# A change to a kernel

A Trainium2 kernel in Tile for eight cores. Each change is traced through the code before it is run; then its result is given, and at the end why.

## The inputs

From the reference program:

~~~python
D_MODEL = 1024
BATCH = 1
SEQ = 256
DEPTH = 2
HGRN_HEADS = 8
HGRN_EXPAND = 128
HGRN_VDIM = 128
HGRN_KEY_WIDTH = HGRN_HEADS * HGRN_EXPAND
HGRN_VAL_WIDTH = HGRN_HEADS * HGRN_VDIM
HGRN_SCALE = HGRN_EXPAND ** -0.5
CHUNK = 64
F_MIN = 1e-6
CONV_CH = D_MODEL
CONV_K = 3
D_FF = 2816
N_EXPERTS = 8
TOP_K = 2
EPS = 1e-6
N_DENSE = (DEPTH + 1) // 2
N_MOE = DEPTH // 2
IN_SPLITS = (HGRN_KEY_WIDTH, HGRN_KEY_WIDTH, HGRN_VAL_WIDTH, HGRN_VAL_WIDTH,
             CONV_CH, CONV_CH, CONV_CH, D_MODEL, D_MODEL)
IN_WIDTH = sum(IN_SPLITS)
kernel_name = "hgrn2_shortconv_gated_merge_moe"
_drawn_inputs = setup_float32
def setup_float32(seed: int = 0) -> dict:
    key = jax.random.key(0)
    ks = jax.random.split(key, 20)
    nrm = lambda k, shape, fan_in: jax.random.normal(k, shape, jnp.float32) * (fan_in ** -0.5)
    gain = lambda k, shape: 1.0 + 0.05 * jax.random.normal(k, shape, jnp.float32)
    return {
        "x": jax.random.normal(ks[0], (BATCH, SEQ, D_MODEL), jnp.float32),
        "w_in": nrm(ks[1], (DEPTH, D_MODEL, IN_WIDTH), D_MODEL),
        "lower_bounds": 0.1 * jax.random.normal(ks[2], (DEPTH, HGRN_KEY_WIDTH), jnp.float32),
        "hgrn_norm_w": gain(ks[3], (DEPTH, HGRN_VDIM)),
        "conv_w": nrm(ks[4], (DEPTH, CONV_K, CONV_CH), CONV_K),
        "w_proj_hgrn": nrm(ks[5], (DEPTH, HGRN_VAL_WIDTH, D_MODEL), HGRN_VAL_WIDTH),
        "w_proj_conv": nrm(ks[6], (DEPTH, CONV_CH, D_MODEL), CONV_CH),
        "w_out": nrm(ks[7], (DEPTH, D_MODEL, D_MODEL), D_MODEL),
        "norm_mix": gain(ks[8], (DEPTH, D_MODEL)),
        "norm_ffn": gain(ks[9], (DEPTH, D_MODEL)),
        "dense_w1": nrm(ks[10], (N_DENSE, D_MODEL, D_FF), D_MODEL),
        "dense_w3": nrm(ks[11], (N_DENSE, D_MODEL, D_FF), D_MODEL),
        "dense_w2": nrm(ks[12], (N_DENSE, D_FF, D_MODEL), D_FF),
        "router_w": nrm(ks[13], (N_MOE, D_MODEL, N_EXPERTS), D_MODEL),
        "expert_w1": nrm(ks[14], (N_MOE, N_EXPERTS, D_MODEL, D_FF), D_MODEL),
        "expert_w3": nrm(ks[15], (N_MOE, N_EXPERTS, D_MODEL, D_FF), D_MODEL),
        "expert_w2": nrm(ks[16], (N_MOE, N_EXPERTS, D_FF, D_MODEL), D_FF),
        "final_norm": gain(ks[17], (D_MODEL,)),
    }
def setup_float32(seed=0):
    import zlib
    import numpy as np
    out = dict(_drawn_inputs(seed))
    spreads = {}
    factors = {'lower_bounds': 4.987}
    for name, (base, spread) in spreads.items():
        noise = np.random.default_rng([zlib.crc32(name.encode()), seed]).standard_normal(out[name].shape)
        drawn = base * np.exp(spread * noise) if base else spread * noise
        out[name] = __import__('jax').numpy.asarray(drawn.astype(out[name].dtype))
    for name, factor in factors.items():
        out[name] = (out[name] * factor).astype(out[name].dtype)
    return out
def setup_inputs():
    return {k: jnp.asarray(v).astype(jnp.bfloat16) for k, v in setup_float32(0).items()}
~~~

## The kernel

This version passes the check below. Parts that the changes do not touch are left out, as marked.

~~~python
import math
import numpy as np
import concourse.bass as bass
from concourse import mybir
BF = mybir.dt.bfloat16
F32 = mybir.dt.float32
H = mybir.dt.float16
AF = mybir.ActivationFunctionType
ALU = mybir.AluOpType
GROUPS = [list(range(8))]
T = 256
EPS = 1e-6
SCALE = 128 ** -0.5
EMAX = 1e17
# ... lines 15 to 17 left out
def input_shard_spec():
    c = ("core_a", "core_b", "hbm")
    return {
        "lower_bounds": (None, c),
        "conv_w": (None, None, c),
# ... lines 23 to 28 left out
        "dense_w2": (None, c, None),
        "expert_w1": (None, c, None, None),
        "expert_w3": (None, c, None, None),
        "expert_w2": (None, c, None, None),
# ... lines 33 to 53 left out
def kernel(tc, ins, outs):
# ... lines 55 to 66 left out
    ctx = [
        tc.sbuf_pool(name="const", bufs=1),
        tc.sbuf_pool(name="wts", bufs=1),
        tc.sbuf_pool(name="act", bufs=1),
        tc.psum_pool(name="psum", bufs=8),
    ]
    cp, wp, ap, pp = [c.__enter__() for c in ctx]
    def ps(shape, dtype=F32):
        return pp.tile(shape, dtype, name="ps", tag="ps")
    def big(name, dtype=H, shape=(128, 8, 256)):
        return ap.tile(list(shape), dtype, name=name, tag="b4", bufs=3)
    def t1(name, dtype=F32):
        return ap.tile([128, 256], dtype, name=name, tag="t1", bufs=8)
    xt = big("xt", BF, (128, 2, 1024))
    xsrc = ins["x"][0].rearrange("(k p) c -> p k c", p=128)
    cst = cp.tile([64, 128], BF, name="cst")
    nc.vector.memset(cst[:], 0.0)
    cc_ = cp.tile([128, NC_], H, name="cc_")
# ... lines 85 to 100 stand in the diff
    def wtile():
        return wp.tile([128, 2048], BF, name="w", tag="w", bufs=NRING)
    def q_mixer(l):
        wv = ins["w_in"][l].rearrange("(k p) (g c) -> p k g c", p=128, g=9)
        srcs = {g: wv[:, :, g, bass.ds(pid * 128, 128)] for g in range(9)}
# ... lines 106 to 120 stand in the diff
            for k0, n in ((0, 4), (4, 4)):
                def go(nm=nm, src=src, k0=k0, n=n):
                    t = wtile()
# ... lines 124 to 140 stand in the diff
            for n in ("expert_w1", "expert_w3"):
                def go(j=j, n=n):
# ... lines 143 to 155 stand in the diff
    q_mixer(1)
    q_experts()
    def behind(i, *gates, kind=None):
        for g in gates:
            tc.add_manual_dep(i.ins, g.ins.name,
# ... lines 161 to 176 stand in the diff
    nc.sync.dma_start(out=ohh[:], in_=cdram[bass.ds(pid, 1), 0:8].to_broadcast([128, 8]))
    fwb = cp.tile([128, 128], BF, name="fwb")
# ... lines 179 to 185 stand in the diff
    dmask = cc_[0:64, O_DM:O_DM + 256].rearrange("p (c s) -> p c s", c=4)
    idb = cp.tile([128, 128], BF, name="idb")
    nc.vector.tensor_copy(idb[:], idh)
# ... lines 189 to 196 stand in the diff
    onef = cp.tile([128, 128], F32, name="onef")
    nc.vector.memset(onef[:], 1.0)
    onesb = cp.tile([128, 128], BF, name="onesb")
    nc.vector.memset(onesb[:], 1.0)
    epsb = cp.tile([128, 1], F32, name="epsb")
    nc.vector.memset(epsb[:], EPS)
    lnsc = cp.tile([128, 1], F32, name="lnsc")
    nc.vector.memset(lnsc[:], math.log(SCALE))
    kk = cp.tile([128, 4, 8, 64], BF, name="kk")
    nc.gpsimd.memset(kk[:], 0.0)
    vp = cp.tile([128, 258], H, name="vp")
    nc.gpsimd.memset(vp[:, 0:2], 0.0)
    hT0 = big("hT0")
    ssq = ap.tile([128, 2], F32, name="ssq")
    junk = big("junk", BF, (128, 2, 1024))
    for tb in range(2):
        nc.scalar.activation(junk[:, tb], xt[:, tb], AF.Square, accum_out=ssq[:, tb:tb + 1])
    pts = []
    for h in range(2):
        pt = ps([128, 4, 256], BF)
        for tb in range(2):
            for k in range(4):
                nc.tensor.transpose(pt[:, k, tb * 128:(tb + 1) * 128],
                                    xt[:, tb, (h * 4 + k) * 128:(h * 4 + k + 1) * 128], idb[:])
        pts.append(pt)
# ... lines 222 to 242 stand in the diff
        behind(nc.vector.tensor_sub(lbd[:], lbb[:, 0], lbb[:, 1]), gate)
        nc.vector.tensor_scalar_min(lbd[:], lbd[:], 80.0)
        nc.scalar.activation(lbd[:], lbd[:], AF.Exp)
        nc.scalar.activation(lbd[:], lbd[:], AF.Ln, bias=1.0)
        nc.scalar.activation(lb_b[:], lbd[:], AF.Exp, scale=-1.0)
# ... lines 248 to 254 stand in the diff
            d = cp.tile([128, 128], H, name=f"cdg{l}{j}")
            nc.gpsimd.tensor_scalar_mul(d[:], idh, cw[:, 42 + 3 * l + j:43 + 3 * l + j])
            cdiag[l, j] = d
    conv_diags(0)
    RW = 148
    class Exchange:
        def __init__(self, *names):
            self.buf = {n: ap.tile([128, 8, RW if n[0] == "x" else 128], F32, name=n, tag="rx_" + n, bufs=1) for n in names}
            self.names = names
            self.cm = tc.collective(replica_groups=GROUPS, shared_outs=[b[:] for b in self.buf.values()], sems=len(names))
            self.c = self.cm.__enter__()
        def send(self, name, src, w, **pattern):
            g = self.buf[name][:, :, 0:w]
            sem = self.c.sems[self.names.index(name)]
            n = self.c.remote_dma_broadcast_einops(g, src, remote_sem=sem, **pattern)
            self.c.wait_inc(sem, n, acquire=[self.buf[name][:]])
            return g
        def ag(self, name, src, w):
            return self.send(name, src, w, repeat="R p f -> S p R f")
        def a2a(self, name, src, w):
            return self.send(name, src, w, rearrange="R p S f -> S p R f")
        def close(self):
            self.cm.__exit__(None, None, None)
# ... lines 278 to 302 stand in the diff
        nc.vector.tensor_scalar_mul(m[:, 0:128].bitcast(H), x_own[:], cw[:, wcol:wcol + 1])
        xsq = ap.tile([128, 256], BF, name="xsq")
# ... lines 305 to 319 stand in the diff
        def tproj(g):
            p = ps([128, 2, 128])
            for tb in range(2):
                for k in range(8):
                    nc.tensor.matmul(p[:, tb], lhsT=hT[:, k, tb * 128:(tb + 1) * 128], rhs=wt[l, g][:, k, :],
                                     start=(tb == 0 and k == 0), stop=(tb == 1 and k == 7))
            return p
        two = lambda t: t[:].rearrange("p (b s) -> p b s", b=2)
        c48 = lambda t: t[:].rearrange("p (c b s) -> p c b s", c=4, s=8)
        pf = tproj(1)
# ... lines 330 to 335 stand in the diff
        nc.scalar.activation(Lf[:], ef[:], AF.Ln, bias=1.0)
        sgf = ap.tile([128, 2, 128], F32, name="sgf")
        logf = ap.tile([128, 2, 128], F32, name="logf")
        if l == 0:
            nc.vector.tensor_scalar(logf[:], Lf[:], -1.0, math.log(1e-6), ALU.mult, ALU.max)
            nc.scalar.activation(sgf[:], Lf[:], AF.Exp, scale=-1.0)
        else:
            nc.scalar.activation(sgf[:], Lf[:], AF.Exp, scale=-1.0)
            ff = ap.tile([128, 2, 128], F32, name="ff", tag="t1", bufs=8)
            nc.vector.tensor_mul(ff[:], sgf[:], omlb_b[:].unsqueeze(1).to_broadcast([128, 2, 128]))
            nc.vector.tensor_add(ff[:], ff[:], lb_b[:].unsqueeze(1).to_broadcast([128, 2, 128]))
            nc.vector.tensor_scalar_max(ff[:], ff[:], 1e-6)
            nc.scalar.activation(logf[:], ff[:], AF.Ln)
        lh = ap.tile([128, 2, 128], H, name="lh")
# ... lines 350 to 359 stand in the diff
        pE = ps([128, 2, 256])
        for i, part in enumerate((lh, ll)):
            for tb in range(2):
                nc.tensor.matmul(pE[:, tb, 0:128 + 2 * NE], lhsT=part[:, tb], rhs=Eh,
                                 start=(i == 0 and tb == 0), stop=(i == 1 and tb == 1))
        kt = ap.tile([128, 2, 128], H, name="kt")
        nc.vector.tensor_scalar(kt[:], sgf[:], -1.0, 1.0, ALU.mult, ALU.add)
        if l == 1:
            nc.vector.tensor_mul(kt[:], kt[:], omlb_h[:].unsqueeze(1).to_broadcast([128, 2, 128]))
# ... lines 369 to 374 stand in the diff
        el = ap.tile([128, 4], F32, name="el")
        nc.vector.tensor_scalar_min(eq[:], eq[:], EMAX)
        nc.scalar.activation(eN[:], pE[:, :, 0:128], AF.Exp, scale=-1.0)
        nc.scalar.activation(eq[:], eq[:], AF.Ln, bias=1.0)
        nc.scalar.activation(ge[:].rearrange("p (b c) n -> p b (c n)", b=2), pE[:, :, 128:128 + 2 * NE], AF.Exp)
        nc.scalar.activation(eq[:], eq[:], AF.Exp, scale=-1.0)
        gate_e = nc.scalar.activation(eP[:], pE[:, :, 0:128], AF.Exp, bias=lnsc[:])
        nc.scalar.activation(el[:].rearrange("p (b c) -> p b c", b=2),
                             pE[:, :, 128:128 + 2 * NE].rearrange("p b (c n) -> p b c n", c=2)[:, :, :, 52], AF.Exp)
        kd = ap.tile([128, 256], BF, name="kd")
        qd = ap.tile([128, 256], BF, name="qd")
        q1 = ap.tile([128, 256], BF, name="q1")
        kS = ap.tile([128, 256], BF, name="kS")
        qs = ap.tile([128, 256], BF, name="qs")
        nc.vector.tensor_mul(two(kd), eN[:], pkt[:])
# ... lines 390 to 399 stand in the diff
            eng.tensor_mul(kk[:, :, i, 0:8 * i].rearrange("p c (j s) -> p c j s", s=8), kd4[:, :, 0:i, :],
                           ge[:, :, OFF[i]:OFF[i] + i].unsqueeze(3).to_broadcast([128, 4, i, 8]))
        for i in (1, 2):
            block_keys(nc.gpsimd, i)
        nc.gpsimd.tensor_mul(c48(kS), c48(kd), gbc(44))
        for i in (7, 6):
            block_keys(nc.vector, i)
        nc.vector.tensor_mul(two(qd), eP[:], pqt[:])
        nc.vector.tensor_mul(c48(q1), c48(qd), gbc(28))
# ... lines 409 to 451 stand in the diff
        Sf = ap.tile([128, 2, 128], F32, name="Sf")
        Sb = ap.tile([128, 3, 128], H, name="Sb")
        nc.scalar.copy(Sf[:, 0], pD[:, 0])
# ... lines 455 to 460 stand in the diff
                             start=(c == 0), stop=False)
        for c in range(4):
            nc.tensor.matmul(pO[:, c * 64:(c + 1) * 64], lhsT=V[:, c, :], rhs=scA[:, c, :],
                             start=False, stop=False)
        ut = t1("ut")
        nc.vector.tensor_mul(ut[:], pu[:], r2[:])
        nc.vector.tensor_mul(vp[:, 2:258], ut[:], pb[:])
# ... lines 468 to 488 stand in the diff
        o2 = ap.tile([128, 256], BF, name="o2")
# ... lines 490 to 495 stand in the diff
        nc.vector.tensor_mul(on[:], pO[:], sgw[:])
        om = ap.tile([128, 128], F32, name="om")
# ... lines 498 to 503 stand in the diff
            nc.vector.tensor_mul(zm[:, i * 256:(i + 1) * 256], p[:], rb[:])
        nc.scalar.activation(zm[:], zm[:], AF.Exp, scale=-1.0)
        nc.vector.tensor_scalar_min(zm[:], zm[:], EMAX)
        nc.scalar.activation(zm[:], zm[:], AF.Ln, bias=1.0)
        nc.scalar.activation(zm[:], zm[:], AF.Exp, scale=-1.0)
        pyb = mm8(wt[l, "w_proj_conv"], ccg)
# ... lines 510 to 531 stand in the diff
        n = 128 if fb < 2 else 96
        pab = []
        for nm in ("dense_w1", "dense_w3"):
            p = ps([128, 256])
            for k in range(8):
                nc.tensor.matmul(p[0:n], lhsT=wt[nm, k][:, fb * 128:fb * 128 + n], rhs=hT[:, k, 0:256],
                                 start=(k == 0), stop=(k == 7))
            pab.append(p)
        if fb == 0:
            rb = bc_rstd(rs)
        za = t1("za")
        nc.vector.tensor_mul(za[0:n], pab[0][0:n], rb[0:n])
        sl = t1("sl")
        last = nc.scalar.activation(sl[0:n], za[0:n], AF.Silu)
        nc.vector.tensor_mul(gf[0:n, fb], sl[0:n], pab[1][0:n])
    exp_table(last)
    ys = ap.tile([128, 8, 128], F32, name="ys", tag="b4", bufs=3)
    for dp in range(4):
        p = ps([128, 2, 256])
        for i in range(2):
# ... lines 552 to 558 stand in the diff
            nc.scalar.copy(ysv, p[:])
        else:
# ... lines 561 to 566 stand in the diff
    yo = t1("yo")
    nc.vector.tensor_mul(yo[:], py[:], rb[:])
    nc.vector.tensor_add(x_own[:], x_own[:], yo[:])
    hT, ss, gate = send_x(ex, "xb", 53)
    ex.close()
    release(8, gate)
    ex = Exchange("ccg", "og", "mg", "xa", "yr", "xc")
    mixer(1, hT, ss, ex)
    MW = 148
# ... lines 576 to 605 stand in the diff
    xkf = xk.rearrange("p r (b c) -> p r b c", b=2)
    ls = ap.tile([128, 2, 9], F32, name="ls")
    gate = nc.vector.tensor_reduce(ls[:], xkf[:, :, :, 64:73].rearrange("p r b c -> p b c r"), mybir.AxisListType.X, ALU.add)
    release(40, gate)
    rt = ap.tile([128, 2], F32, name="rt")
    act_rstd(rt[:].unsqueeze(2), ls[:, :, 8:9], 1024)
    m8 = ap.tile([128, 2, 8], F32, name="m8")
    for tb in range(2):
        nc.vector.max(m8[:, tb], ls[:, tb, 0:8])
    lmul = ap.tile([128, 2, 8], F32, name="lmul")
    nc.vector.tensor_mul(lmul[:], ls[:, :, 0:8], oneh[:].unsqueeze(1).to_broadcast([128, 2, 8]))
    gw = ap.tile([128, 8, 2], F32, name="gw")
    lo = gw[:, 0]
    nc.vector.tensor_reduce(lo, lmul[:], mybir.AxisListType.X, ALU.add)
# ... lines 620 to 634 stand in the diff
    nc.tensor.matmul(ppos[:, 1:2], lhsT=trih, rhs=selh[:, 1:2], start=False, stop=False)
    nc.tensor.matmul(ppos[:, 2:3], lhsT=onesh[:], rhs=selh[:, 0:1], start=False, stop=False)
    nc.tensor.matmul(ppos[:, 2:3], lhsT=onesh[:], rhs=selh[:, 1:2], start=False, stop=True)
    pos = ap.tile([128, 4], F32, name="pos")
    nc.vector.tensor_copy(pos[:, 0:3], ppos[:, 0:3])
    cnt = ap.tile([128, 2], mybir.dt.int32, name="cnt")
    nc.vector.tensor_scalar_max(cnt[:, 0:1], pos[:, 2:3], 64.0)
    n1 = nc.tensor.value_load(cnt[0:1, 0:1], min_val=64, max_val=256)
    r1 = nc.tensor.shape_register(0)
    mv = nc.tensor.move_shape([r1], [[(1, n1)]])
# ... lines 645 to 666 stand in the diff
        pt = pab[fb % 3]
        for w_i, nm in enumerate(("expert_w1", "expert_w3")):
            for k in range(8):
                after_mv(nc.tensor.matmul(dyn(pt[:, w_i]), lhsT=wt[nm, j][:, k, s_i * 128:(s_i + 1) * 128],
                                          rhs=dyn(he[:, k]), start=(k == 0 and w_i == 0), stop=(k == 7 and w_i == 1)))
        sl = t1("sl")
        i = nc.scalar.activation(sl[:], pt[:, 0], AF.Silu)
        ges[fb] = ap.tile([128, 256], BF, name="ge_", tag="ge_", bufs=4)
        nc.vector.tensor_mul(ges[fb][:], sl[:], pt[:, 1])
        return i
    def down(fb):
        j, s_i = divmod(fb, 2)
        for d in range(8):
            after_mv(nc.tensor.matmul(dyn(acc[d // 2][:, d % 2]), lhsT=wt["expert_w2", j][:, s_i, d * 128:(d + 1) * 128],
                                      rhs=dyn(ges[fb][:]), start=(fb == 0 and d % 2 == 0), stop=(fb == 21 and d % 2 == 1)))
    LAG = 2
    for fb in range(22):
        last = up(fb)
        if fb == 1:
            acc += [zeroed() for _ in range(2)]
        if fb == 4:
            for tb in range(2):
                nc.vector.tensor_scalar(Sg[:, tb], iot, pos[:, tb:tb + 1], gw[:, 5, tb:tb + 1], ALU.is_equal, ALU.mult)
            pst = ps([128, 2, 256], H)
            for tb in range(2):
                for sb_ in range(2):
                    nc.tensor.transpose(pst[:, sb_, tb * 128:(tb + 1) * 128], Sg[:, tb, sb_ * 128:(sb_ + 1) * 128], idh)
            SgT = ap.tile([128, 2, 256], H, name="SgT")
            nc.vector.tensor_copy(SgT[:], pst[:])
        if fb >= LAG:
            down(fb - LAG)
    exp_table(last)
    for fb in range(22 - LAG, 22):
        down(fb)
    yT = big("yT")
    yb = big("yb", H, (128, 2, 1024))
    for i in range(4):
        if i % 2:
            nc.scalar.copy(yT[:, 2 * i:2 * i + 2], acc[i][:])
        else:
            nc.vector.tensor_copy(yT[:, 2 * i:2 * i + 2], acc[i][:])
        pyt = ps([128, 2, 256], H)
        for h in range(2):
            for sb_ in range(2):
                nc.tensor.transpose(pyt[:, sb_, h * 128:(h + 1) * 128], yT[:, 2 * i + h, sb_ * 128:(sb_ + 1) * 128], idh)
        if i % 2:
            nc.vector.tensor_copy(yb[:, :, i * 256:(i + 1) * 256], pyt[:])
        else:
            nc.scalar.copy(yb[:, :, i * 256:(i + 1) * 256], pyt[:])
    ys = ap.tile([128, 8, 128], F32, name="ys", tag="b4", bufs=3)
    for dp in range(4):
        p = ps([128, 2, 256])
# ... lines 719 to 731 stand in the diff
            nc.tensor.matmul(pfin[:, tb], lhsT=yr[:, r, tb * 128:(tb + 1) * 128], rhs=idh,
                             start=(r == 0 and tb == 0), stop=(r == 7 and tb == 1))
    fin = ap.tile([128, 2, 128], F32, name="fin")
    nc.vector.tensor_add(fin[:], x1t[:], pfin[:])
# ... lines 736 to 739 left out
    for tb in range(2):
        nc.scalar.activation(fsq[:, tb], fin[:, tb], AF.Square, accum_out=m2f[:, tb, 64:65])
    nc.vector.tensor_mul(msg2[:, :, 0:128], fin[:], fwb[:].unsqueeze(1).to_broadcast([128, 2, 128]))
    xf = ex.ag("xc", m2f[:].rearrange("p b c -> p (b c)"), 132)
    ex.close()
    xf4 = xf.bitcast(H).rearrange("p r (b c) -> p r b c", b=2)
    xff = xf.rearrange("p r (b c) -> p r b c", b=2)
    fs = ap.tile([128, 2, 1], F32, name="fs")
    nc.vector.tensor_reduce(fs[:], xff[:, :, :, 64:65].rearrange("p r b c -> p b c r"), mybir.AxisListType.X, ALU.add)
    rf = ap.tile([128, 2], F32, name="rf")
# ... lines 750 to 756 stand in the diff
~~~

## The check

Each version is built for the chip and then run in the instruction-level simulator with its race detector on. The run must end, and the outputs must be finite and agree with the reference within bounds. A version can fail by a data race, a semaphore race, a deadlock, NaN or inf, wrong values, a read of memory that it has not written, or a refusal by the build. The simulator fills memory that was never written with NaN and refuses most reads of bytes that still belong to an earlier tile. Tile gives a tile its slot at its first write; tiles of one tag take their slots in the order in which the code first writes them, while other ready work may be reordered; a deadlock over slots is found when the kernel is built.

## Change 1, to the kernel above

~~~diff
--- before.py
+++ after.py
@@ -85,16 +85,16 @@
     for tb in range(2):
         nc.scalar.dma_start(out=xt[:, tb], in_=xsrc[:, tb])
     nc.scalar.dma_start(out=cc_[:], in_=cdram[:])
-    nc.scalar.dma_start(out=cst[0:16, :], in_=ins["norm_mix"].rearrange("l (k p) -> (l k) p", p=128))
-    nc.scalar.dma_start(out=cst[40:42, :], in_=ins["hgrn_norm_w"][:, :])
-    nc.scalar.dma_start(out=cst[42:48, :], in_=ins["conv_w"].rearrange("l j c -> (l j) c"))
-    nc.scalar.dma_start(out=cst[48:50, :], in_=ins["lower_bounds"][:, :])
     nc.scalar.preload_act_table_set("natural_log_exp_and_others")
+    nc.sync.dma_start(out=cst[0:16, :], in_=ins["norm_mix"].rearrange("l (k p) -> (l k) p", p=128))
+    nc.sync.dma_start(out=cst[40:42, :], in_=ins["hgrn_norm_w"][:, :])
+    nc.sync.dma_start(out=cst[42:48, :], in_=ins["conv_w"].rearrange("l j c -> (l j) c"))
     pid = nc.sync.partition_id()
     xo_t = ap.tile([128, 2, 128], BF, name="xo_t")
+    cst2 = cp.tile([4, 128], BF, name="cst2")
     def own_loads():
-        nc.sync.dma_start(out=cst[50:52, :], in_=ins["norm_ffn"][:, bass.ds(pid * 128, 128)])
-        nc.sync.dma_start(out=cst[52:54, :], in_=ins["norm_mix"][:, bass.ds(pid * 128, 128)])
+        nc.sync.dma_start(out=cst2[0:2, :], in_=ins["norm_ffn"][:, bass.ds(pid * 128, 128)])
+        nc.sync.dma_start(out=cst2[2:4, :], in_=ins["norm_mix"][:, bass.ds(pid * 128, 128)])
         nc.sync.dma_start(out=xo_t[:], in_=xsrc[:, :, bass.ds(pid * 128, 128)])
     wt = {}
     queue = []
@@ -106,15 +106,14 @@
         for n in ("w_proj_conv", "w_proj_hgrn", "w_out"):
             srcs[n] = ins[n][l].rearrange("(k p) c -> p k c", p=128)
         for a, b in ((1, 0), (2, 6), (4, 5), (3, 7), (8, "w_proj_conv"), ("w_proj_hgrn", "w_out")):
-            def go(a=a, b=b):
-                t = wtile()
-                r = []
-                for i, n in enumerate((a, b)):
-                    v = t[:, i * 1024:(i + 1) * 1024].rearrange("p (k c) -> p k c", k=8)
-                    r.append(nc.sync.dma_start(out=v, in_=srcs[n]))
-                    wt[l, n] = v
-                return r
-            queue.append(go)
+            def go(a=a, b=b, t=[]):
+                t.append(wtile())
+                wt[l, a] = t[0][:, 0:1024].rearrange("p (k c) -> p k c", k=8)
+                return nc.sync.dma_start(out=wt[l, a], in_=srcs[a])
+            def go2(b=b, t=go.__defaults__[2]):
+                wt[l, b] = t[0][:, 1024:2048].rearrange("p (k c) -> p k c", k=8)
+                return nc.sync.dma_start(out=wt[l, b], in_=srcs[b])
+            queue.extend([go, go2])
     def q_dense():
         for nm in ("dense_w1", "dense_w3"):
             src = ins[nm][0].rearrange("(k p) c -> p k c", p=128)
@@ -124,17 +123,17 @@
                     v = t[:, 0:n * 352].rearrange("p (k c) -> p k c", k=n)
                     for k in range(n):
                         wt[nm, k0 + k] = v[:, k, :]
-                    return [nc.sync.dma_start(out=v, in_=src[:, k0:k0 + n])]
+                    return nc.sync.dma_start(out=v, in_=src[:, k0:k0 + n])
                 queue.append(go)
         def go_a():
             t = wtile()
             v = t[:].rearrange("p (k c) -> p k c", k=2)
             wt["dense_w2", 0], wt["dense_w2", 1] = v[:, 0], v[:, 1]
-            return [nc.sync.dma_start(out=v, in_=ins["dense_w2"][0, 0:256].rearrange("(k p) c -> p k c", p=128))]
+            return nc.sync.dma_start(out=v, in_=ins["dense_w2"][0, 0:256].rearrange("(k p) c -> p k c", p=128))
         def go_b():
             t = wtile()
             wt["dense_w2", 2] = t[:, 0:1024]
-            return [nc.sync.dma_start(out=t[0:96, 0:1024], in_=ins["dense_w2"][0, 256:352])]
+            return nc.sync.dma_start(out=t[0:96, 0:1024], in_=ins["dense_w2"][0, 256:352])
         queue.extend([go_a, go_b])
     def q_experts():
         for j in range(11):
@@ -143,13 +142,13 @@
                     t = wtile()
                     v = t[:].rearrange("p (k c) -> p k c", k=8)
                     wt[n, j] = v
-                    return [nc.sync.dma_start(out=v, in_=ins[n][0, 0].rearrange("(k p) c -> p k c", p=128)[:, :, j * 256:(j + 1) * 256])]
+                    return nc.sync.dma_start(out=v, in_=ins[n][0, 0].rearrange("(k p) c -> p k c", p=128)[:, :, j * 256:(j + 1) * 256])
                 queue.append(go)
             def go2(j=j):
                 t = wtile()
                 v = t[:].rearrange("p (k c) -> p k c", k=2)
                 wt["expert_w2", j] = v
-                return [nc.sync.dma_start(out=v, in_=ins["expert_w2"][0, 0, j * 256:(j + 1) * 256, :].rearrange("(k p) c -> p k c", p=128))]
+                return nc.sync.dma_start(out=v, in_=ins["expert_w2"][0, 0, j * 256:(j + 1) * 256, :].rearrange("(k p) c -> p k c", p=128))
             queue.append(go2)
     q_mixer(0)
     q_dense()
@@ -161,16 +160,23 @@
                               mybir.DependencyInfo(kind or mybir.DependencyClass.Sync, mybir.DependencyReason.DATA),
                               reason="order")
         return i
+    NOSYNC = mybir.DependencyClass.NoSync
     def exp_table(gate):
-        behind(nc.scalar.preload_act_table_set("natural_log_exp_and_others"), gate, kind=mybir.DependencyClass.NoSync)
+        behind(nc.scalar.preload_act_table_set("natural_log_exp_and_others"), gate, kind=NOSYNC)
+    def silu_table(gate):
+        behind(nc.scalar.preload_act_table_set("silu_and_others"), gate, kind=NOSYNC)
+    def keep_warm(n, prev):
+        t = ps([128, 512])
+        for _ in range(n):
+            behind(nc.tensor.matmul(t[:], lhsT=onesb[:], rhs=warm[:], start=True, stop=True), prev, kind=NOSYNC)
     def release(n, gate=None):
         for _ in range(min(n, len(queue))):
             d = queue.pop(0)()
             if gate is not None:
-                behind(d[0], gate)
+                behind(d, gate)
                 gate = None
+    release(4)
     own_loads()
-    release(2)
     rw = cp.tile([128, 8], BF, name="rw")
     nc.sync.dma_start(out=rw[:], in_=ins["router_w"][0])
     ohh = cp.tile([128, 8], H, name="ohh")
@@ -179,7 +185,7 @@
     nc.sync.dma_start(out=fwb[:], in_=ins["final_norm"][bass.ds(pid * 128, 128)].unsqueeze(0).to_broadcast([128, 128]))
     lbb = cp.tile([128, 2, 128], BF, name="lbb")
     nc.sync.dma_start(out=lbb[:], in_=ins["lower_bounds"][:, :].unsqueeze(0).to_broadcast([128, 2, 128]))
-    release(10)
+    release(14)
     idh = cc_[:, 0:128]
     trih = cc_[:, O_TRI:O_TRI + 128]
     iot = cc_[:, O_IO:O_IO + 256]
@@ -189,8 +195,9 @@
     idf = cp.tile([128, 128], F32, name="idf")
     nc.vector.tensor_copy(idf[:], idh)
     Eh = cc_[:, O_E:O_E + 128 + 2 * NE]
-    zrow = cp.tile([1, 512], BF, name="zrow")
-    nc.vector.memset(zrow[:], 0.0)
+    warm = cp.tile([128, 512], BF, name="warm")
+    nc.vector.memset(warm[:], 0.0)
+    zrow = warm[0:1, :]
     oneh = cp.tile([128, 8], F32, name="oneh")
     onesh = cp.tile([128, 128], H, name="onesh")
     nc.vector.memset(onesh[:], 1.0)
@@ -222,21 +229,25 @@
     pc = ps([128, 64], BF)
     nc.tensor.transpose(pc[:, 0:64], cst[0:64, :], idb[0:64, 0:64])
     cw = cp.tile([128, 64], F32, name="cw")
-    nc.vector.tensor_copy(cw[:], pc[:])
+    nc.vector.tensor_copy(cw[:, 0:50], pc[:, 0:50])
     for k in range(8):
-        if k % 4 < 2:
+        if k in (2, 5, 7):
+            nc.scalar.mul(hT0[:, k], pts[k // 4][:, k % 4], cw[:, k:k + 1])
+        else:
             nc.vector.tensor_scalar_mul(hT0[:, k], pts[k // 4][:, k % 4], cw[:, k:k + 1])
-        else:
-            nc.scalar.mul(hT0[:, k], pts[k // 4][:, k % 4], cw[:, k:k + 1])
-    po = ps([128, 256], BF)
-    for tb in range(2):
-        nc.tensor.transpose(po[:, tb * 128:(tb + 1) * 128], xo_t[:, tb, :], idb[:])
     x_own = ap.tile([128, 256], F32, name="x_own")
-    nc.scalar.copy(x_own[:], po[:])
+    def own_x():
+        po = ps([128, 256], BF)
+        for tb in range(2):
+            nc.tensor.transpose(po[:, tb * 128:(tb + 1) * 128], xo_t[:, tb, :], idb[:])
+        nc.vector.tensor_copy(x_own[:], po[:])
+        pc2 = ps([128, 4], BF)
+        nc.tensor.transpose(pc2[:], cst2[:], idb[0:4, 0:4])
+        nc.vector.tensor_copy(cw[:, 50:54], pc2[:])
     def late_constants(gate):
         behind(nc.vector.tensor_copy(oneh[:], ohh[:]), gate)
-        rwn = cp.tile([128, 8], F32, name="rwn")
-        nc.vector.tensor_scalar_mul(rwn[:], rw[:], cw[:, 51:52])
+        rwh = cp.tile([128, 8], H, name="rwh")
+        nc.vector.tensor_copy(rwh[:], rw[:])
         lbd = cp.tile([128, 128], F32, name="lbd")
         lb_b = cp.tile([128, 128], F32, name="lb_b")
         omlb_b = cp.tile([128, 128], F32, name="omlb_b")
@@ -248,7 +259,7 @@
         nc.vector.tensor_scalar(omlb_b[:], lb_b[:], -1.0, 1.0, ALU.mult, ALU.add)
         omlb_h = cp.tile([128, 128], H, name="omlb_h")
         nc.vector.tensor_copy(omlb_h[:], omlb_b[:])
-        return rwn, lb_b, omlb_b, omlb_h
+        return rwh, lb_b, omlb_b, omlb_h
     cdiag = {}
     def conv_diags(l):
         for j in range(3):
@@ -278,25 +289,34 @@
     def act_rstd(dst, src, n):
         lnt = ap.tile(list(dst.shape), F32, name="lnt", tag="lnt", bufs=2)
         nc.scalar.activation(lnt[:], src, AF.Ln, bias=epsb[:], scale=1.0 / n)
-        nc.scalar.activation(dst, lnt[:], AF.Exp, scale=-0.5)
+        return nc.scalar.activation(dst, lnt[:], AF.Exp, scale=-0.5)
+    rs_exp = []
     def token_rstd(ss):
         rs = ap.tile([128, 2], F32, name="rs")
-        act_rstd(rs[:], ss, 1024)
+        rs_exp.append(act_rstd(rs[:], ss, 1024))
         return rs
     def bc_rstd(rs):
-        dg = ap.tile([128, 2, 128], F32, name="dg", tag="t1", bufs=8)
+        rh = ap.tile([128, 2], H, name="rh")
+        rl = ap.tile([128, 2], F32, name="rl")
+        nc.vector.tensor_copy(rh[:], rs[:])
+        nc.vector.tensor_sub(rl[:], rs[:], rh[:])
+        dg = ap.tile([128, 2, 2, 128], H, name="dg", tag="t1", bufs=8)
         prs = ps([128, 256])
         for tb in range(2):
-            nc.vector.tensor_scalar_mul(dg[:, tb], idf[:], rs[:, tb:tb + 1])
-        for tb in range(2):
-            nc.tensor.matmul(prs[:, tb * 128:(tb + 1) * 128], lhsT=onef[:], rhs=dg[:, tb], start=(tb == 0), stop=(tb == 1))
+            nc.vector.tensor_scalar_mul(dg[:, 0, tb], idh, rs[:, tb:tb + 1])
+            nc.vector.tensor_scalar_mul(dg[:, 1, tb], idh, rl[:, tb:tb + 1])
+        for i in range(2):
+            for tb in range(2):
+                nc.tensor.matmul(prs[:, tb * 128:(tb + 1) * 128], lhsT=onesh[:], rhs=dg[:, i, tb],
+                                 start=(i == 0 and tb == 0), stop=(i == 1 and tb == 1))
         rb = ap.tile([128, 256], F32, name="rb")
         nc.scalar.copy(rb[:], prs[:])
         return rb
+    pe_last = [None]
     def mm8(w, g):
         p = ps([128, 256])
         for k in range(8):
-            nc.tensor.matmul(p[:], lhsT=w[:, k, :], rhs=g[:, k, 0:256], start=(k == 0), stop=(k == 7))
+            pe_last[0] = nc.tensor.matmul(p[:], lhsT=w[:, k, :], rhs=g[:, k, 0:256], start=(k == 0), stop=(k == 7))
         return p
     def send_x(ex, name, wcol):
         m = ap.tile([128, 130], F32, name="xmsg")
@@ -305,15 +325,16 @@
         nc.scalar.activation(xsq[:], x_own[:], AF.Square)
         pss = ps([128, 2])
         for tb in range(2):
-            nc.tensor.matmul(pss[:, tb:tb + 1], lhsT=xsq[:, tb * 128:(tb + 1) * 128], rhs=onesb[:, 0:1],
+            pe = nc.tensor.matmul(pss[:, tb:tb + 1], lhsT=xsq[:, tb * 128:(tb + 1) * 128], rhs=onesb[:, 0:1],
                              start=(tb == 0), stop=(tb == 1))
         sent = nc.vector.tensor_copy(m[:, 128:130], pss[:])
         g = ex.ag(name, m[:], 130)
         release(2, sent)
+        keep_warm(11, pe)
         ss = ap.tile([128, 2], F32, name="ss")
         gate = nc.vector.tensor_reduce(ss[:], g[:, :, 128:130].rearrange("p r b -> p b r"), mybir.AxisListType.X, ALU.add)
         return g[:, :, 0:128].bitcast(H), ss, gate
-    def mixer(l, hT, ss, ex):
+    def mixer(l, hT, ss, ex, extra=lambda: None):
         rs = token_rstd(ss[:])
         nrs = ap.tile([128, 2], F32, name="nrs")
         nc.vector.tensor_scalar_mul(nrs[:], rs[:], -1.0)
@@ -330,6 +351,7 @@
         ef = ap.tile([128, 2, 128], F32, name="ef", tag="t1", bufs=8)
         for tb in range(2):
             nc.scalar.activation(ef[:, tb], pf[:, tb], AF.Exp, scale=nrs[:, tb:tb + 1])
+        rb = bc_rstd(rs)
         pq = tproj(0)
         nc.vector.tensor_scalar_min(ef[:], ef[:], EMAX)
         Lf = ap.tile([128, 2, 128], F32, name="Lf", tag="t1", bufs=8)
@@ -350,10 +372,19 @@
         ll = ap.tile([128, 2, 128], H, name="ll")
         nc.vector.tensor_copy(lh[:], logf[:])
         nc.vector.tensor_sub(ll[:], logf[:], lh[:])
-        rb = bc_rstd(rs)
         r2 = ap.tile([128, 256], F32, name="r2")
         nc.gpsimd.tensor_mul(r2[:], rb[:], rb[:])
-        pu = mm8(wt[l, 6], hT)
+        p4 = ps([64, 2, 2])
+        for h in range(2):
+            nc.tensor.matmul(p4[:, h], lhsT=idf[:, h * 64:(h + 1) * 64], rhs=rs[:], start=(h == 0), stop=(h == 1))
+        r4 = ap.tile([64, 2, 2], F32, name="r4")
+        nc.vector.tensor_copy(r4[:], p4[:])
+        V = ap.tile([64, 4, 128], H, name="V")
+        pV = ps([64, 4, 128])
+        for c in range(4):
+            for k in range(8):
+                nc.tensor.matmul(pV[:, c], lhsT=hT[:, k, c * 64:(c + 1) * 64], rhs=wt[l, 2][:, k, :],
+                                 start=(c == 0 and k == 0), stop=(c == 3 and k == 7))
         eq = ap.tile([128, 2, 128], F32, name="eq")
         for tb in range(2):
             nc.scalar.activation(eq[:, tb], pq[:, tb], AF.Exp, scale=nrs[:, tb:tb + 1])
@@ -369,6 +400,7 @@
         pkt = ps([128, 2, 128], H)
         for tb in range(2):
             nc.tensor.transpose(pkt[:, tb], kt[:, tb], idh)
+        pu = mm8(wt[l, 6], hT)
         eN = ap.tile([128, 2, 128], F32, name="eN")
         eP = ap.tile([128, 2, 128], F32, name="eP")
         ge = ap.tile([128, 4, NE], F32, name="ge")
@@ -390,10 +422,10 @@
         qh = ap.tile([128, 2, 128], H, name="qh")
         for tb in range(2):
             nc.vector.scalar_tensor_tensor(qh[:, tb], pq[:, tb], rs[:, tb:tb + 1], eq[:, tb], ALU.mult, ALU.mult)
+        pqt = ps([128, 2, 128], H)
+        for tb in range(2):
+            nc.tensor.transpose(pqt[:, tb], qh[:, tb], idh)
         pb = mm8(wt[l, 4], hT)
-        pqt = ps([128, 2, 128], H)
-        for tb in range(2):
-            nc.tensor.transpose(pqt[:, tb], qh[:, tb], idh)
         kd4 = kd[:].rearrange("p (c j s) -> p c j s", c=4, s=8)
         gbc = lambda a: ge[:, :, a:a + 8].unsqueeze(3).to_broadcast([128, 4, 8, 8])
         def block_keys(eng, i):
@@ -409,43 +441,19 @@
         for i in (5, 4, 3):
             block_keys(nc.vector, i)
         nc.gpsimd.tensor_mul(c48(qs), c48(qd), gbc(36))
-        p4 = ps([64, 2, 2])
-        for h in range(2):
-            nc.tensor.matmul(p4[:, h], lhsT=idf[:, h * 64:(h + 1) * 64], rhs=rs[:], start=(h == 0), stop=(h == 1))
-        r4 = ap.tile([64, 2, 2], F32, name="r4")
-        nc.scalar.copy(r4[:], p4[:])
-        V = ap.tile([64, 4, 128], H, name="V")
-        pV = ps([64, 4, 128])
-        def values(c):
-            for k in range(8):
-                nc.tensor.matmul(pV[:, c], lhsT=hT[:, k, c * 64:(c + 1) * 64], rhs=wt[l, 2][:, k, :],
-                                 start=(c == 0 and k == 0), stop=(c == 3 and k == 7))
-        values(0)
-        values(1)
+        for c in range(4):
+            nc.scalar.mul(V[:, c], pV[:, c], r4[:, c % 2, c // 2:c // 2 + 1])
+        pk = ps([64, 3, 128], BF)
+        for c in range(3):
+            nc.tensor.transpose(pk[:, c, :], kS[:, c * 64:(c + 1) * 64], idb[:])
+        kST = ap.tile([64, 3, 128], BF, name="kST")
+        nc.vector.tensor_copy(kST[:], pk[:])
         pB = ps([64, 4, 64])
         for c in range(4):
             nc.tensor.matmul(pB[:, c, :], lhsT=kd[:, c * 64:(c + 1) * 64], rhs=qd[:, c * 64:(c + 1) * 64],
                              start=(c == 0), stop=(c == 3))
         scB = ap.tile([64, 4, 64], H, name="scB")
         nc.vector.tensor_mul(scB[:], pB[:], dmask)
-        values(2)
-        values(3)
-        for c in range(4):
-            nc.scalar.mul(V[:, c], pV[:, c], r4[:, c % 2, c // 2:c // 2 + 1])
-        pg = mm8(wt[l, 3], hT)
-        pA = ps([64, 4, 64])
-        for c in range(4):
-            for i in range(8):
-                nc.tensor.matmul(pA[:, c, 8 * i:8 * i + 8], lhsT=kk[:, c, i, :],
-                                 rhs=q1[:, c * 64 + 8 * i:c * 64 + 8 * i + 8],
-                                 start=(c == 0 and i == 0), stop=(c == 3 and i == 7))
-        pk = ps([64, 3, 128], BF)
-        for c in range(3):
-            nc.tensor.transpose(pk[:, c, :], kS[:, c * 64:(c + 1) * 64], idb[:])
-        kST = ap.tile([64, 3, 128], BF, name="kST")
-        nc.vector.tensor_copy(kST[:], pk[:])
-        scA = ap.tile([64, 4, 64], H, name="scA")
-        nc.scalar.copy(scA[:], pA[:])
         pD = ps([128, 3, 128])
         for c in range(3):
             nc.tensor.matmul(pD[:, c, :], lhsT=kST[:, c, :], rhs=V[:, c, :], start=(c == 0), stop=(c == 2))
@@ -455,6 +463,24 @@
         nc.vector.scalar_tensor_tensor(Sf[:, 1], Sf[:, 0], el[:, 1:2], pD[:, 1], ALU.mult, ALU.add)
         nc.vector.scalar_tensor_tensor(Sb[:, 2], Sf[:, 1], el[:, 2:3], pD[:, 2], ALU.mult, ALU.add)
         nc.scalar.copy(Sb[:, 0:2], Sf[:])
+        pg = mm8(wt[l, 3], hT)
+        zg = t1("zg")
+        nc.vector.tensor_mul(zg[:], pg[:], rb[:])
+        sg = t1("sg")
+        nc.scalar.activation(sg[:], zg[:], AF.Exp, scale=-1.0)
+        nc.vector.tensor_scalar_min(sg[:], sg[:], EMAX)
+        nc.scalar.activation(sg[:], sg[:], AF.Ln, bias=1.0)
+        nc.scalar.activation(sg[:], sg[:], AF.Exp, scale=-1.0)
+        sgw = t1("sgw")
+        nc.vector.scalar_tensor_tensor(sgw[:], zg[:], cw[:, 40 + l:41 + l], sg[:], ALU.mult, ALU.mult)
+        pA = ps([64, 4, 64])
+        for c in range(4):
+            for i in range(8):
+                nc.tensor.matmul(pA[:, c, 8 * i:8 * i + 8], lhsT=kk[:, c, i, :],
+                                 rhs=q1[:, c * 64 + 8 * i:c * 64 + 8 * i + 8],
+                                 start=(c == 0 and i == 0), stop=(c == 3 and i == 7))
+        scA = ap.tile([64, 4, 64], H, name="scA")
+        nc.scalar.copy(scA[:], pA[:])
         pO = ps([128, 256])
         for c in range(4):
             nc.tensor.matmul(pO[:, c * 64:(c + 1) * 64], lhsT=V[:, c, :], rhs=scB[:, c, :],
@@ -468,21 +494,6 @@
         pcg = mm8(wt[l, 5], hT)
         ct = t1("ct")
         nc.vector.tensor_mul(ct[:], pcg[:], rb[:])
-        pcv = ps([128, 256])
-        for j in range(3):
-            nc.tensor.matmul(pcv[:], lhsT=cdiag[l, j][:], rhs=vp[:, j:j + 256], start=(j == 0), stop=(j == 2))
-        ccm = ap.tile([128, 128], F32, name="ccm")
-        nc.vector.tensor_mul(ccm[:].bitcast(H), ct[:], pcv[:])
-        ccg = ex.ag("ccg", ccm[:], 128).bitcast(H)
-        zg = t1("zg")
-        nc.vector.tensor_mul(zg[:], pg[:], rb[:])
-        sg = t1("sg")
-        nc.scalar.activation(sg[:], zg[:], AF.Exp, scale=-1.0)
-        nc.vector.tensor_scalar_min(sg[:], sg[:], EMAX)
-        nc.scalar.activation(sg[:], sg[:], AF.Ln, bias=1.0)
-        nc.scalar.activation(sg[:], sg[:], AF.Exp, scale=-1.0)
-        sgw = t1("sgw")
-        nc.vector.scalar_tensor_tensor(sgw[:], zg[:], cw[:, 40 + l:41 + l], sg[:], ALU.mult, ALU.mult)
         for c in range(1, 4):
             nc.tensor.matmul(pO[:, c * 64:(c + 1) * 64], lhsT=Sb[:, c - 1, :], rhs=qs[:, c * 64:(c + 1) * 64],
                              start=False, stop=(c == 3))
@@ -490,6 +501,12 @@
         nc.scalar.activation(o2[:], pO[:], AF.Square)
         pN = ps([128, 256])
         nc.tensor.matmul(pN[:], lhsT=onesb[:], rhs=o2[:], start=True, stop=True)
+        pcv = ps([128, 256])
+        for j in range(3):
+            nc.tensor.matmul(pcv[:], lhsT=cdiag[l, j][:], rhs=vp[:, j:j + 256], start=(j == 0), stop=(j == 2))
+        ccm = ap.tile([128, 128], F32, name="ccm")
+        nc.vector.tensor_mul(ccm[:].bitcast(H), ct[:], pcv[:])
+        ccg = ex.ag("ccg", ccm[:], 128).bitcast(H)
         ro = t1("ro")
         act_rstd(ro[:], pN[:], 128)
         on = t1("on")
@@ -498,6 +515,7 @@
         sent = nc.vector.tensor_mul(om[:].bitcast(H), on[:], ro[:])
         og = ex.ag("og", om[:], 128).bitcast(H)
         release(2, sent)
+        extra()
         zm = ap.tile([128, 512], F32, name="zm")
         for i, g in enumerate((8, 7)):
             p = mm8(wt[l, g], hT)
@@ -510,22 +528,25 @@
         mb = t1("mb")
         nc.vector.tensor_mul(mb[:], pyb[:], zm[:, 0:256])
         pya = mm8(wt[l, "w_proj_hgrn"], og)
+        ya = pe_last[0]
         ma = t1("ma")
         nc.vector.tensor_mul(ma[:], pya[:], zm[:, 256:512])
         mm = ap.tile([128, 128], F32, name="mm")
         sent = nc.vector.tensor_add(mm[:].bitcast(H), ma[:], mb[:])
         mg = ex.ag("mg", mm[:], 128).bitcast(H)
         release(2, sent)
+        keep_warm(9, ya)
         pw = mm8(wt[l, "w_out"], mg)
         nc.vector.tensor_add(x_own[:], x_own[:], pw[:])
         return gate_e
     ex = Exchange("ccg", "og", "mg", "xa", "yr", "xb")
-    gate = mixer(0, hT0, ssq, ex)
-    rwn, lb_b, omlb_b, omlb_h = late_constants(gate)
+    gate = mixer(0, hT0, ssq, ex, own_x)
+    rwh, lb_b, omlb_b, omlb_h = late_constants(gate)
     conv_diags(1)
     hT, ss, gate = send_x(ex, "xa", 50)
-    release(3, gate)
+    release(4, gate)
     rs = token_rstd(ss[:])
+    silu_table(rs_exp[-1])
     rb = None
     gf = ap.tile([128, 3, 256], H, name="gf")
     for fb in range(3):
@@ -552,7 +573,7 @@
             d = 2 * dp + i
             for fb in range(3):
                 n = 128 if fb < 2 else 96
-                nc.tensor.matmul(p[:, i], lhsT=wt["dense_w2", fb][0:n, d * 128:(d + 1) * 128], rhs=gf[0:n, fb],
+                pe = nc.tensor.matmul(p[:, i], lhsT=wt["dense_w2", fb][0:n, d * 128:(d + 1) * 128], rhs=gf[0:n, fb],
                                  start=(i == 0 and fb == 0), stop=(i == 1 and fb == 2))
         ysv = ys[:, 2 * dp:2 * dp + 2].bitcast(H)
         if dp % 2:
@@ -561,6 +582,7 @@
             nc.vector.tensor_copy(ysv, p[:])
     yr = ex.a2a("yr", ys[:], 128).bitcast(H)
     release(2, last)
+    keep_warm(10, pe)
     py = ps([128, 256])
     for r in range(8):
         nc.tensor.matmul(py[:], lhsT=idh, rhs=yr[:, r, 0:256], start=(r == 0), stop=(r == 7))
@@ -576,30 +598,36 @@
     msgf = ap.tile([128, 2, MW // 2], F32, name="msg")
     nc.vector.memset(msgf[:, :, 64:], 0.0)
     msg = msgf[:].rearrange("p b c -> p (b c)").bitcast(H).rearrange("p (b c) -> p b c", b=2)
-    xsq = t1("xsq")
+    xsq = ap.tile([128, 256], BF, name="xsq")
     nc.scalar.activation(xsq[:], x_own[:], AF.Square)
     xw = ap.tile([128, 256], H, name="xw")
+    xwl = ap.tile([128, 256], H, name="xwl")
     nc.vector.tensor_scalar_mul(xw[:], x_own[:], cw[:, 51:52])
+    nc.vector.scalar_tensor_tensor(xwl[:], x_own[:], cw[:, 51:52], xw[:], ALU.mult, ALU.subtract)
     ptk = ps([128, 2, 128], H)
     for tb in range(2):
         nc.tensor.transpose(ptk[:, tb], xw[:, tb * 128:(tb + 1) * 128], idh)
     plg = ps([128, 2, 16])
     for tb in range(2):
-        nc.tensor.matmul(plg[:, tb, 0:8], lhsT=x_own[:, tb * 128:(tb + 1) * 128], rhs=rwn[:], start=(tb == 0), stop=False)
-        nc.tensor.matmul(plg[:, tb, 8:9], lhsT=xsq[:, tb * 128:(tb + 1) * 128], rhs=onef[:, 0:1], start=False, stop=(tb == 1))
+        nc.tensor.matmul(plg[:, tb, 8:9], lhsT=xsq[:, tb * 128:(tb + 1) * 128], rhs=onesb[:, 0:1], start=(tb == 0), stop=False)
+    for i, part in enumerate((xw, xwl)):
+        for tb in range(2):
+            pe = nc.tensor.matmul(plg[:, tb, 0:8], lhsT=part[:, tb * 128:(tb + 1) * 128], rhs=rwh[:],
+                                  start=False, stop=(i == 1 and tb == 1))
     nc.vector.tensor_copy(msg[:, :, 0:128], ptk[:])
     sent = nc.vector.tensor_copy(msgf[:, :, 64:73], plg[:, :, 0:9])
     xk = ex.ag("xa", msgf[:].rearrange("p b c -> p (b c)"), MW)
     release(2, sent)
     def zeroed():
         t = ps([128, 2, 256])
-        nc.tensor.matmul(t[:].rearrange("p a b -> p (a b)"), lhsT=zrow[:, 0:128], rhs=zrow[:], start=True, stop=True)
+        nc.tensor.matmul(t[:].rearrange("p a b -> p (a b)"), lhsT=zrow[:, 0:128], rhs=zrow, start=True, stop=True)
         return t
     px1 = ps([128, 2, 128])
     for tb in range(2):
         nc.tensor.transpose(px1[:, tb], x_own[:, tb * 128:(tb + 1) * 128], idf[:])
     x1t = ap.tile([128, 2, 128], F32, name="x1t")
     nc.scalar.copy(x1t[:], px1[:])
+    keep_warm(5, pe)
     pab = [zeroed() for _ in range(3)]
     acc = [zeroed() for _ in range(2)]
     xk4 = xk.bitcast(H).rearrange("p r (b c) -> p r b c", b=2)
@@ -620,15 +648,16 @@
     m0, m1 = m8[:, :, 0], m8[:, :, 1]
     selh = ap.tile([128, 2], H, name="selh")
     nc.vector.tensor_tensor(selh[:], lo, m1, ALU.is_ge)
+    self_ = gw[:, 6]
+    nc.vector.tensor_copy(self_, selh[:])
     nc.vector.tensor_add(gw[:, 1], m0, m1)
     nc.vector.scalar_tensor_tensor(gw[:, 2], lo, -2.0, gw[:, 1], ALU.mult, ALU.add)
     nc.vector.tensor_mul(gw[:, 2], gw[:, 2], rt[:])
     nc.vector.tensor_scalar_min(gw[:, 2], gw[:, 2], 80.0)
-    nc.scalar.activation(gw[:, 3], gw[:, 2], AF.Exp)
+    silu_table(nc.scalar.activation(gw[:, 3], gw[:, 2], AF.Exp))
     nc.vector.tensor_scalar_add(gw[:, 3], gw[:, 3], 1.0)
     nc.vector.reciprocal(gw[:, 4], gw[:, 3])
     nc.vector.tensor_mul(gw[:, 5], gw[:, 4], selh[:])
-    nc.vector.tensor_mul(gw[:, 6], rt[:], selh[:])
     ppos = ps([128, 4])
     nc.tensor.matmul(ppos[:, 0:1], lhsT=trih, rhs=selh[:, 0:1], start=True, stop=False)
     nc.tensor.matmul(ppos[:, 1:2], lhsT=onesh[:], rhs=selh[:, 0:1], start=False, stop=False)
@@ -645,22 +674,27 @@
     def after_mv(i):
         tc.add_manual_dep(i.ins, mv.ins.name,
                           mybir.DependencyInfo(mybir.DependencyClass.NoSync, mybir.DependencyReason.DATA), reason="shape")
-    S = ap.tile([128, 2, 256], H, name="S")
+    dyn = lambda a: a.shape_from_register(r1)
+    S = ap.tile([128, 2, 256], BF, name="S")
+    xn = big("xn", BF, (128, 2, 1024))
+    xnv = lambda tb, a, b: xn[:, tb].rearrange("p (r c) -> p r c", r=8)[:, a:b]
+    nc.scalar.mul(xnv(0, 0, 8), xk4[:, :, 0, 0:128], rt[:, 0:1])
+    nc.scalar.mul(xnv(1, 0, 4), xk4[:, 0:4, 1, 0:128], rt[:, 1:2])
     Sg = ap.tile([128, 2, 256], H, name="Sg")
     for tb in range(2):
-        nc.vector.tensor_scalar(S[:, tb], iot, pos[:, tb:tb + 1], gw[:, 6, tb:tb + 1], ALU.is_equal, ALU.mult)
+        nc.vector.tensor_scalar(S[:, tb], iot, pos[:, tb:tb + 1], self_[:, tb:tb + 1], ALU.is_equal, ALU.mult)
+    nc.vector.tensor_scalar_mul(xnv(1, 4, 8), xk4[:, 4:8, 1, 0:128], rt[:, 1:2])
     he = big("he", BF)
     for kp in range(4):
         pgt = ps([128, 2, 256])
         for i in range(2):
             for tb in range(2):
-                nc.tensor.matmul(pgt[:, i], lhsT=xk4[:, 2 * kp + i, tb, 0:128], rhs=S[:, tb],
-                                 start=(i == 0 and tb == 0), stop=(i == 1 and tb == 1))
+                after_mv(nc.tensor.matmul(dyn(pgt[:, i]), lhsT=xn[:, tb, (2 * kp + i) * 128:(2 * kp + i + 1) * 128], rhs=dyn(S[:, tb]),
+                                          start=(i == 0 and tb == 0), stop=(i == 1 and tb == 1)))
         if kp % 2:
             nc.scalar.copy(he[:, 2 * kp:2 * kp + 2], pgt[:])
         else:
             nc.vector.tensor_copy(he[:, 2 * kp:2 * kp + 2], pgt[:])
-    dyn = lambda a: a.shape_from_register(r1)
     ges = {}
     def up(fb):
         j, s_i = divmod(fb, 2)
@@ -719,13 +753,14 @@
         for i in range(2):
             d = 2 * dp + i
             for sb_ in range(2):
-                nc.tensor.matmul(p[:, i], lhsT=yb[:, sb_, d * 128:(d + 1) * 128], rhs=SgT[:, sb_],
+                pe = nc.tensor.matmul(p[:, i], lhsT=yb[:, sb_, d * 128:(d + 1) * 128], rhs=SgT[:, sb_],
                                  start=(i == 0 and sb_ == 0), stop=(i == 1 and sb_ == 1))
         if dp % 2:
             nc.scalar.copy(ys[:, 2 * dp:2 * dp + 2].bitcast(H), p[:])
         else:
             nc.vector.tensor_copy(ys[:, 2 * dp:2 * dp + 2].bitcast(H), p[:])
     yr = ex.a2a("yr", ys[:], 128).bitcast(H)
+    keep_warm(12, pe)
     pfin = ps([128, 2, 128])
     for tb in range(2):
         for r in range(8):
@@ -750,7 +785,11 @@
     act_rstd(rf[:].unsqueeze(2), fs[:], 1024)
     ot = big("ot", BF, (128, 2, 1024))
     for tb in range(2):
-        nc.vector.tensor_scalar_mul(ot[:, tb].rearrange("p (r c) -> p r c", r=8), xf4[:, :, tb, 0:128], rf[:, tb:tb + 1])
+        o3 = ot[:, tb].rearrange("p (r c) -> p r c", r=8)
+        if tb:
+            nc.scalar.mul(o3, xf4[:, :, tb, 0:128], rf[:, tb:tb + 1])
+        else:
+            nc.vector.tensor_scalar_mul(o3, xf4[:, :, tb, 0:128], rf[:, tb:tb + 1])
         nc.sync.dma_start(out=out[tb * 128:(tb + 1) * 128, :], in_=ot[:, tb])
     for c in reversed(ctx):
         c.__exit__(None, None, None)
~~~

### Trace

1. The hunks, in order.
 - Constants: the `cst` loads move to the sync queue, the row 48:50 load goes, and the new `cst2` [4,128] takes `norm_ffn` and the own part of `norm_mix`.
 - Weight queue: `go`/`go2` with a shared list `t` split each mixer tile into two entries, and every closure returns one DMA. Tag `w`.
 - Helpers: `silu_table`, `keep_warm` (one `ps` bank each), `release`; counts become 4 and 14.
 - `warm` [128,512] replaces `zrow`, which becomes `warm[0:1, :]`.
 - `cw[:, 0:50]` is copied early and `cw[:, 50:54]` in `own_x`, with `x_own`. `rwn` becomes fp16 `rwh`.
 - `bc_rstd`: fp16 high and low parts, `dg` [128,2,2,128].
 - `send_x`, `mixer`: warm matmuls; `rb`, `p4`, `pV`, `pk`, `pg`, `pA`, `pcv` reordered; `extra()`.
 - Dense part: `release(4, gate)`, `silu_table`, `keep_warm(10, pe)`.
 - Router: `xsq` bf16, `xwl`, two-part logits in `plg`.
 - Gather: `self_`, bf16 `S`, new `xn` in tag `b4`, `dyn` matmuls into `pgt`.
 - Tail: `keep_warm(12, pe)`, and one output half on ScalarE.

2. Constants. Does any column of `cw` lose its writer? `cst` is set to zero in full, so the transpose of `cst[0:64, :]` reads written rows. Reads before `own_x` are 0..7, 40 and 42..44, all under 50. Column 50 is first read in `send_x(ex, "xa", 50)`, 51 in the router, 53 in `send_x(ex, "xb", 53)`. `own_x` runs inside `mixer(0, hT0, ssq, ex, own_x)`, before all three and before `nc.vector.tensor_add(x_own[:], x_own[:], pw[:])`. In the printed code `cw[:, 48:50]` has no reader; the lower bounds come through `lbb`. `pc2` is a bf16 transpose of [4,128] into [128,4], an even run of 2-byte elements. Closed.

3. Weight queue. Is `t=[]` shared between loop trips? The default is made anew at each `def`, so each pair has its own list, and `go.__defaults__[2]` is that list. Mixer 0 has 12 entries and dense has 4 + 2 = 6; 4 + 14 = 18 releases both. Then og 2, mg 2, xa 2, `release(4, gate)` and `release(2, last)` make 12, all of mixer 1, before `mixer(1, hT, ss, ex)`. After that come 2 + 8 expert entries, then 2 + 2 + 2, and `release(40, gate)` empties the rest. Every `wt` key exists when it is read. Fewer tiles than before are requested by `mixer(1)` (28 against 33), so slot waits on sync come no earlier. `NRING` is not printed; a mixer 1 tile takes over at the earliest a tile whose readers come earlier in the code.

4. PSUM slots in the mixer, eight in all. Up to `pcv` the order is pf, prs, pq, p4, pV, pE, pkt, pu, pqt, pb, pk, pB, pD, pg, pA, pO, pcg, pN, pcv. Under strict rotation, pqt follows pf, pb follows prs, pk follows pq, pD follows pV, pg follows pE, and pO follows pu. Does pO wait for something that waits for pO? The last reader of `pu` is `nc.vector.tensor_mul(ut[:], pu[:], r2[:])`, later in the code, but its inputs are only `pu` and `r2`, and its slot in tag `t1` waits for nothing that needs pO, so it can run as ready work. pN follows pb, whose reader is the product into `vp`, before pN. No cycle.

5. Tag `t1`, eight slots. For l = 1: ef, dg, Lf, ff, zg, sg, sgw, ut, ct, ro, on. ct takes the slot of ef, long dead; `dg` is 2·2·128·2 = 1024 bytes, as a [128,256] fp32 tile. Closed.

6. `bc_rstd`. The first matmul has start; it clears the bits of the bank, so tb=1 of part 0 overwrites and part 1 adds. `dg[:, 0]` rounds rs to fp16 and `dg[:, 1]` carries the remainder. The Trainium skill's PSUM page describes this use of one `first_mm` per bank with disjoint columns. Closed.

7. Moved mixer parts. `kST` needs `kS` (written by GpSimd earlier), `pD` needs `kST` and `V`, and `V` needs `r4` and `pV`; all have their writers above them. `scA` is written before `pO` reads it. `pk` in bf16 is evacuated by VectorE. GpSimd's `r2` reads `rb` in SBUF, not PSUM. Closed.

8. `keep_warm`. `warm` and `onesb` are set before the first call. Each call fills one [128,512] fp32 bank, 2 KiB, that nobody reads; PE writes PSUM in issue order. In the router, three `pab` and two `acc` follow it: 5 live, and one of the remaining slots serves each `pgt`. Two more `acc` and `pst` give 8, after `pgt` is done. Closed.

9. Router. `plg[:, 0, 8:9]` has the only start; `plg[:, 1, 8:9]` and the `xw` part find clear bits and overwrite; the `xwl` part adds. Columns 0..8 of both tb are written before `plg[:, :, 0:9]` is read. The two fp16 parts keep about 22 bits, so the top-two choice should hold. Closed.

10. `xn`. Tag `b4` order: xt, hT0, junk, ys, xn, he, yT, yb, ys, ot over 3 slots. xn follows hT0, he follows junk, yb follows xn after the gather, and ys follows he after the last `up`. The scalar and vector writes cover r 0..7 at tb=0 and 0..3 plus 4..7 at tb=1: all 2048 elements. Closed.

11. Gather. Does the copy read only what the matmuls wrote? The tile is fresh: `pgt = ps([128, 2, 256])`. The writes are now `dyn(pgt[:, i])` with `rhs=dyn(S[:, tb])`, where `dyn` takes its width from `r1`, loaded with `n1`, the count kept between 64 and 256. Before, each matmul wrote all 256 columns of `pgt[:, i]`.

12. One trip, kp=0, with `n1` = 64: i=0 writes columns 0..63 of `pgt[:, 0]` at tb=0 and adds at tb=1; i=1 writes 0..63 of `pgt[:, 1]`. Columns 64..255 of both get nothing. Then `nc.vector.tensor_copy(he[:, 2 * kp:2 * kp + 2], pgt[:])` reads all 512 columns. kp=1 (ScalarE), kp=2 and kp=3 (ScalarE) repeat it.

13. Could something else write the rest? `first_mm` clears bits, not data, by the Trainium skill's PSUM page, so it does not count as a write. `pab` and `acc`, which also take `dyn` outputs, come from `zeroed()`, whose matmul fills [128,2,256] first; `pgt` does not. With 256 tokens, two choices each and eight experts, the counts sum to 512, so a core would need every token to choose its expert to have 256. Six or more cores must stay below 256. The leftover columns hold what an earlier `ps` tile left in that bank.

14. Would it matter numerically? `up` reads `dyn(he[:, k])`, so the stale columns are not used in sums. That removes wrong values as the outcome, but the copy itself is still a read of bytes that belong to an earlier tile.

15. Remaining places. `ys`, `yr` and `pfin` keep their shapes. The ScalarE output half reads `xf4` and `rf`, both written. `silu_table` follows an Exp by a NoSync edge on the same engine, and in the code only Silu and copies or multiplies come before `exp_table`.

16. Weighing. One fault was found: the full-width copies from `pgt` after register-width matmuls, on nearly every core and every schedule. Nothing earlier fails in the printed lines. The forecast is that the simulator refuses the read of `pgt` columns from `n1` upward; the doubt left is whether that check covers a PSUM copy whose extra columns no later step uses.

Verdict before the run: it reads memory that it has not written, or goes out of bounds (chance of passing: 10 in 100).

### Result

The version read memory that it had not written, or went out of bounds.

~~~text
concourse.bass_interp.WorkerFailure: Worker process crashed during simulation: 1 (exit code 1), 2 (exit code 1), 3 (exit code 1), 4 (exit code 1), 5 (exit code 1), 6 (exit code 1), 7 (exit code 1), 8 (exit code 1)
Worker 1 raised RuntimeError: Attempt to read data for psum tensor ps_1418 (id: 85) accessed memory that's potentially conflicting with
- ps_603 (line 75, id: 29)
- ps_999 (line 75, id: 53)
- ps_1295 (line 75, 
~~~

## Trying a fix

Steps 11 to 13 found it. ps_1418 is very likely a `pgt`; ps_603, ps_999 and ps_1295, in the cut list of worker 1, are earlier tiles from line 75, the `ps` allocation. The repair is to write `pgt` in full before the dynamic matmuls, as `zeroed()` does for `pab`.

~~~diff
--- before.py
+++ after.py
@@ -687,5 +687,5 @@
     he = big("he", BF)
     for kp in range(4):
-        pgt = ps([128, 2, 256])
+        pgt = zeroed()
         for i in range(2):
             for tb in range(2):
~~~

The zero matmul writes all 512 columns on TensorE, ahead of the gather matmuls in queue order. Their first start clears bits and leaves the zeros beyond `n1`, so both copies read bytes of this tile. No slot is added: three `pab`, two `acc` and up to three `pgt` make eight. The risk is a later fault that the crash hid, or a message tile other than `pgt`; neither has a printed line behind it. Chance of passing: 86 in 100.

The patched version passed the check.

The run confirms that the read came from a `pgt` tile, since nothing else changed; the patched version was not run on a chip. The patch cures the fault: `zeroed()` writes all 512 columns before each copy, and the gather keeps its register width. It adds four zero matmuls, one per trip. The printed lines show no other such tile to mend.

## Why change 1 failed

The deciding rule, from the check's statement, is that most reads of bytes still belonging to an earlier tile are refused, here that of a copy whose extra columns no later step uses. Before the change each gather matmul wrote all 256 columns of `pgt[:, i]`, which protected the copies.

On a chip the stale columns would only fill `he` beyond `n1`, and `up` reads `dyn(he[:, k])`, so by the code no result uses them (not run).

The trace in hindsight. Steps 11 to 13 decided it. Step 10 has one false detail: the Square activations write `junk` before anything writes `hT0`, and a tile gets its slot at its first write, so under strict rotation `xn` follows `junk` and `he` follows `hT0`. Both are dead by then, so its conclusion stands. Step 5's list of tag `t1` leaves out `mb` and `ma`, which come after `on`; they fall on the slots of `ff` and `zg`, whose readers are done. Step 14's finding that the stale columns do not enter the sums agrees with the code. The result settles step 16's doubt: the refusal does cover a PSUM copy whose extra columns no later step uses. Step 3 rested on the unprinted `NRING`, and step 4 assumed strict slot rotation. The patched version passes with the rest of the change unaltered, so no second fault shows up in the simulator.

To carry over. When a matmul's output width is moved to a shape register, compare every later read of that PSUM tile with the smallest width the register can hold. A full-width copy needs a tile that was written in full first, even if the extra columns are never used.
